# A change to a kernel

A Trainium2 kernel in raw Bass. Each change is traced through the code before it is run; then its result is given, and at the end why.

## The inputs

From the reference program:

~~~python
D_MODEL = 1024
BATCH = 1
SEQ = 256
DEPTH = 1
DEC_BATCH = 8
DEC_SEQ = 4
PAST_LEN = 2048
PAGE_SIZE = 128
D_MIX = D_MODEL
W_RWKV = D_MIX // 2
N_R = 64
H_R = W_RWKV // N_R
LORA_W = D_MODEL // 16
LORA_A = D_MODEL // 16
LORA_G = D_MODEL // 8
R_PROJ = 3 * W_RWKV + LORA_W + LORA_A + LORA_G
GN_EPS = 64e-5
W_GDN = D_MIX - W_RWKV
D_G = 128
H_G = W_GDN // D_G
GDN_CONV_DIM = 3 * W_GDN
CONV_W = 4
G_PROJ = GDN_CONV_DIM + W_GDN + 2 * H_G
P_TOT = R_PROJ + G_PROJ
GDN_CHUNK = 64
N_MEM = 256
H_X = 4
D_X = D_MODEL // H_X
N_EXPERTS = 32
TOP_K = 4
D_FF = D_MODEL
SWIGLU_LIMIT = 7.0
SWIGLU_ALPHA = 1.702
MOE_BLOCK = 128
RMS_EPS = 1e-6
kernel_name = 'hymba_rwkv7_gdn_memx_moe_step'
F32 = jnp.float32
~~~

The reference program's inputs, by name, type and shape:

~~~text
x_prompt: float32 [1, 256, 1024]
x_sample: float32 [8, 4, 1024]
mem_prompt: float32 [1, 256, 1024]
state_rwkv: float32 [1, 8, 8, 64, 64]
state_rwkv_shift: float32 [1, 8, 1792]
state_gdn: float32 [1, 8, 4, 128, 128]
state_gdn_conv: float32 [1, 8, 3, 1536]
cache_mem_k: float32 [1, 8, 256, 4, 256]
cache_mem_v: float32 [1, 8, 256, 4, 256]
norm_mix: float32 [1, 1024]
w_in: float32 [1, 1024, 3848]
mu_shift: float32 [1, 1792]
w0: float32 [1, 512]
w2_decay: float32 [1, 64, 512]
a0: float32 [1, 512]
a2_iclr: float32 [1, 64, 512]
g2_gate: float32 [1, 128, 512]
k_k: float32 [1, 512]
k_a: float32 [1, 512]
r_k: float32 [1, 8, 64]
lnx_w: float32 [1, 512]
lnx_b: float32 [1, 512]
conv_w: float32 [1, 4, 1536]
a_log: float32 [1, 4]
dt_bias: float32 [1, 4]
gdn_norm_w: float32 [1, 128]
w_out: float32 [1, 1024, 1024]
norm_cross: float32 [1, 1024]
norm_mem: float32 [1, 1024]
wq_x: float32 [1, 1024, 1024]
wk_x: float32 [1, 1024, 1024]
wv_x: float32 [1, 1024, 1024]
wo_x: float32 [1, 1024, 1024]
norm_ffn: float32 [1, 1024]
router_w: float32 [1, 1024, 32]
router_b: float32 [1, 32]
w1_e: float32 [1, 32, 1024, 2048]
b1_e: float32 [1, 32, 2048]
w2_e: float32 [1, 32, 1024, 1024]
b2_e: float32 [1, 32, 1024]
final_norm: float32 [1024]
~~~

## The kernel

This version passes the check below. Parts that the changes do not touch are left out, as marked.

~~~python
import math
from contextlib import ExitStack
import concourse.bass as bass
from concourse import mybir
F32 = mybir.dt.float32
I32 = mybir.dt.int32
ALU = mybir.AluOpType
ACT = mybir.ActivationFunctionType
AXX = mybir.AxisListType.X
P = 128
D = 1024
KC = D // P
TP, NB, TS = 256, 8, 4
NS = NB * TS
T = TP + NS
# ... lines 16 to 30 left out
NM = 256
HX, DX = 4, 256
# ... lines 33 to 55 left out
def semaphores(nc, st, prefix):
    made = []
    def make(name):
        made.append(nc.alloc_semaphore(f"{prefix}_{name}"))
        return made[-1]
    st.callback(DEAD.extend, made)
    return make
# ... lines 63 to 66 left out
        def sb(st, name, shape, dt=F32, side="left"):
            return st.enter_context(nc.sbuf_tensor(name, shape, dt, side=side))
        ps = outer.enter_context(nc.psum_tensor("ps", [P, 8, 512], F32))
# ... lines 70 to 82 left out
class Ahead:
    def __init__(self, nc, a, outer, sb):
        self.nc, self.a, self.outer, self.sb = nc, a, outer, sb
    def start(self):
        sem = semaphores(self.nc, self.outer, "ah")
# ... lines 88 to 108 left out
        self.w1_d = w1_view(self.a)
        self.w2_d = self.a["w2_e"][0].rearrange("e (p h c) n -> p h e c n", h=2, c=HK)
        self.w2_rows = self.a["w2_e"][0].rearrange("e (p c) n -> p e c n", c=KC)
    def first_experts(self, sp):
        a = self.a
        sp.dma_start(self.rw, a["router_w"][0].rearrange("(p c) e -> p c e", c=KC)).then_inc(self.rt_in, 16)
        sp.dma_start(self.gfx, a["norm_ffn"][0].rearrange("(h p c) -> p h c", h=2, c=HK)).then_inc(self.rt_in, 16)
        sp.dma_start(self.rb, a["router_b"][0].partition_broadcast(P)).then_inc(self.rt_in, 16)
        load_w1(sp, a, self, 1)
        for h in range(2):
            sp.dma_start(self.w2[:, h].unsqueeze(1), self.w2_d[:, h, 0:1]).then_inc(self.w2_in[h], 16)
        for h, w in enumerate((self.wc, self.wd)):
            sp.dma_start(w[:, :, :].unsqueeze(1), self.w1_d[h][:, 1:2]).then_inc(self.w1_in1[h], 16)
def mixer(nc, a, out, ahead, sb, ps, ident, ones, x, g8, stat, eps, kvb):
    st = ExitStack()
    with st:
        m = Tiles()
        m.v_out = semaphores(nc, st, "mv")("v_out")
        m.yT = ahead.yT
        m.kvb, m.stat = kvb, stat
        m.spare = kvb[:, KC * NM:]
        rk = ExitStack()
        with rk:
            mix_heads(nc, a, out, ahead, sb, ps, ident, ones, x, g8, eps, m, rk)
        ahead.more()
        ahead.big = kvb
        attention(nc, a, out, ahead, sb, ps, ident, ones, x, g8, stat, eps, m)
def mix_heads(nc, a, out, ahead, sb, ps, ident, ones, x, g8, eps, m, st):
    m.lvl = sb(st, "lvl", [P, 7, P])
    m.tri = sb(st, "tri", [P, P])
    m.tr64 = sb(st, "tr64", [P, 2, P])
    m.tr4 = sb(st, "tr4", [P, 2, P])
    m.stri = sb(st, "stri", [P, P])
    m.head64 = sb(st, "head64", [P, P])
    m.blk4 = sb(st, "blk4", [P, P])
# ... lines 144 to 166 left out
    keep = semaphores(nc, st, "mx")
# ... lines 168 to 171 left out
    m.stage_in, m.sst_in = (semaphores(nc, states, "st")(n) for n in ("stage_in", "sst_in"))
    m.kv = MemoryKV(nc, a, out, sb(st, "wkv", [P, MemoryKV.NW, KC, DX]), keep, ident, ps, m.hTm, *kv_views(m.kvb))
# ... lines 174 to 177 left out
    m.kv.k_tm = sb(st, "k_tm", [P, 2, 2, DX])
# ... lines 179 to 192 left out
        self.kind, self.i, self.group, self.at, self.n = kind, i, group, at, n
def pieces():
    cols, seq = [], []
    def group(c0, tiles):
        n = sum(min(P, w) for _, _, w in tiles)
        at = 0
# ... lines 199 to 201 left out
        cols.append((c0, n))
# ... lines 203 to 210 left out
def front(nc, a, out, sb, ps, ident, ones, x, g8, eps, m):
    with ExitStack() as st:
        sem = semaphores(nc, st, "in")
# ... lines 214 to 247 left out
        def load_w(eng, g):
            c0, n = cols[g]
            eng.dma_start(wst[g % NG][:, :, 0:n], w_view[:, :, c0:c0 + n]).then_inc(w_in[g % NG], 16)
# ... lines 251 to 264 left out
        pc, px, pi, av, kk, tmp = (part[:, j * PAIRS * T:(j + 1) * PAIRS * T].rearrange("p (q t) -> p q t", q=PAIRS)
                                   for part in (m.kvb, rw3) for j in range(3))
# ... lines 267 to 282 left out
        v_turned, v_kept, v_spread = sem("v_turned"), sem("v_kept"), sem("v_spread")
# ... lines 284 to 290 left out
        with nc.Block() as block:
            @block.sync
            def _(sp):
# ... lines 294 to 297 left out
                c0, n = cols[0]
                for half, done in enumerate((lead_in, w_in[0])):
                    cs = slice(KC // 2 * half, KC // 2 * half + KC // 2)
                    sp.dma_start(wst[0][:, cs, 0:n], w_view[:, cs, c0:c0 + n]).then_inc(done, 16)
# ... lines 302 to 403 left out
            def _(pe):
# ... lines 405 to 516 left out
                def turn_rows():
                    pe.wait_ge(ev, 14)
                    pe.wait_ge(mem_ok, 2)
                    pe.wait_ge(v_kept, 1)
# ... lines 521 to 532 left out
                def norms(g, b):
                    pe.wait_ge(*((v_kept, 1), (moved, 1))[g])
# ... lines 535 to 595 left out
            def _(act):
                def empty(t):
# ... lines 598 to 600 left out
                    if q.kind == "r":
# ... lines 602 to 604 left out
                        nc.scalar.copy(pr[:, t % 4, 1:1 + TP], src[:, 0:TP])
                        nc.scalar.copy(v[:, :, 1:], samples(src[:, TP:]))
                        nc.scalar.copy(v[:, :, 0], sprev[:, q.i, :])
                        nc.scalar.copy(last[:, q.i, :], src[:, TP - 1::TS]).then_inc(ev, 1)
                    elif q.kind == "ba":
                        nc.scalar.copy(ba[:, :], ps[:, b, 0:T]).then_inc(ev, 1)
                    elif q.kind == "c":
# ... lines 612 to 615 left out
                        nc.scalar.copy(pg[:, s, NJ:NJ + TP], src[:, 0:TP])
                        nc.scalar.copy(v[:, :, NJ:], samples(src[:, TP:]))
                        nc.scalar.copy(v[:, :, 0:NJ], samples(cprev[:, q.i, :]))
                        nc.scalar.copy(lastc[:, q.i, :].rearrange("p (k j) -> p k j", j=NJ),
# ... lines 620 to 646 left out
                for t in range(len(seq)):
# ... lines 648 to 675 left out
                    elif t == 10:
                        for p in pairs:
                            act.wait_ge(g_done, p + 1)
                            nc.scalar.copy(m.gate[:, p, :], ps[:, 2 + p, 0:T]).then_inc(gate_ok, 1)
# ... lines 680 to 682 left out
                    elif t == 14:
# ... lines 684 to 689 left out
                        for h in range(2):
                            r = slice(64 * h, 64 * h + 64)
                            ins = nc.scalar.copy(v_s[r, :, :, NS * h:NS * h + NS],
# ... lines 693 to 719 left out
                    elif t == 22:
# ... lines 721 to 723 left out
                        for i, b in enumerate((1, 2, 4, 5)):
                            n = min(512, R_PROJ - 512 * i)
                            ins = nc.scalar.copy(row[:, 512 * i:512 * i + n], ps[:1 + NB, b, 0:n])
# ... lines 727 to 747 left out
                for i in range(1, 3):
                    act.wait_ge(rows_t, 2 + i)
                    nc.scalar.copy(m.rowc[:(1 + NB) * NJ, 512 * i:512 * i + 512], ps[:(1 + NB) * NJ, 1 + i, :])
            @block.vector
            def _(dve):
# ... lines 753 to 916 left out
                ins.then_inc(v_kept, 1)
# ... lines 918 to 960 left out
def over(ap, n, at=1):
# ... lines 962 to 965 left out
class Inversion:
    def __init__(self, nc, ps, ident, m, sem, flats, own, mb, gmx, tinv, tinvg):
# ... lines 968 to 971 left out
        at = [mb[:, 0:U, 0, :], mb[:, U:2 * U, 0, :], gd]
# ... lines 973 to 1029 left out
        def diagonal(act):
            nc.scalar.copy(gd[low], gmx[low, :, 0, low]).then_inc(gd_ok, 1)
            nc.scalar.copy(gd[high], gmx[high, :, 0, high]).then_inc(gd_ok, 1)
        def copies(act):
            act.wait_ge(m.state_out, 16 * 8 * PAIRS)
            for kind, lv, g in order:
                if kind == "X":
                    act.wait_ge(x_done[g], lv)
                    nc.scalar.copy(xt[g], out_of((kind, lv, g))).then_inc(x_ok[g], 1)
            act.wait_ge(n_done, 1)
            nc.scalar.copy(tt[2][low], blocks(ps[:, n_bank, :])[low]).then_inc(n_ok, 1)
        def copy_p(act):
            act.wait_ge(p_done, 1)
            nc.scalar.copy(xt[2][high], blocks(ps[:, p_bank, :])[high]).then_inc(p_ok, 1)
# ... lines 1044 to 1079 left out
class MemoryKV:
    NW = 2
    def __init__(self, nc, a, a_out, w, sem, ident, ps, hTm, kT, vtm):
        self.nc, self.ident, self.ps, self.hTm, self.kT, self.vtm = nc, ident, ps, hTm, kT, vtm
        self.w = w
        self.w_in = [sem(f"kv_in{j}") for j in range(self.NW)]
        self.summed, self.kept = sem("kv_sum"), sem("kv_kept")
        self.stored = [sem(f"kv_out{j}") for j in range(2)]
        self.k_out = a_out[6][0, 0].rearrange("(i p) h d -> p i h d", p=P)
        self.v_out = a_out[7][0, 0].rearrange("(i p) h d -> p i (h d)", p=P)
        self.src = [a[n][0].rearrange("(p c) n -> p c n", c=KC) for n in ("wk_x", "wv_x")]
        self.stages = [q for j in range(HX) for q in (("k", j), ("turn", j))] + [("v", j) for j in range(HX)]
        self.other = {("turn", 0): 3, ("turn", 1): 1, ("v", 1): 5}
    def at(self, kind, j):
        return self.stages.index((kind, j))
    def load(self, sp, n):
        if n >= self.NW:
            old = n - self.NW
            sp.wait_ge(self.summed, 1 + self.at(*(("k", old) if old < HX else ("v", old - HX))))
        sp.dma_start(self.w[:, n % self.NW], self.src[n // HX][:, :, DX * (n % HX):DX * (n % HX) + DX]).then_inc(
            self.w_in[n % self.NW], 16)
    def store_k(self, sp, j):
        sp.wait_ge(self.kept, self.at("k", j) + 1)
        sp.dma_start(self.k_out[:, :, j], self.k_tm[:, j % 2]).then_inc(self.stored[j % 2], 16)
    def store_v(self, sp, done):
        sp.dma_start(self.v_out, self.vtm).then_inc(done, 16)
    def first_half(self, pe, kind, j):
        n = j + HX * (kind == "v")
        pe.wait_ge(self.w_in[n % self.NW], 16 * (n // self.NW + 1))
        before = [s for s in self.stages[:self.at(kind, j)] if self.bank(s) == self.bank((kind, j))]
        if before:
            pe.wait_ge(self.kept, self.at(*before[-1]) + 1)
        self.part(pe, kind, j, 0)
    def second_half(self, pe, kind, j):
        self.part(pe, kind, j, 1).then_inc(self.summed, 1)
    def product(self, pe, kind, j):
        self.first_half(pe, kind, j)
        self.second_half(pe, kind, j)
    def bank(self, stage):
        return self.other.get(stage, 6)
    def part(self, pe, kind, j, i):
        n = j + HX * (kind == "v")
        for c in range(KC):
            ins = self.nc.tensor.matmul(self.ps[:, self.bank((kind, j)), DX * i:DX * i + DX],
                                        self.hTm[:, c, P * i:P * i + P], self.w[:, n % self.NW, c, :],
                                        start=(c == 0), stop=(c == KC - 1))
        return ins
    def turn(self, pe, j):
        pe.wait_ge(self.kept, self.at("turn", j))
        for u in range(2):
            for i in range(2):
                n = 2 * j + u
                ins = self.nc.tensor.transpose(self.ps[:, self.bank(("turn", j)), DX * u + P * i:DX * u + P * i + P],
                                               self.k_tm[:, j % 2, i, P * u:P * u + P], self.ident[:])
        ins.then_inc(self.summed, 1)
    def take(self, act, kind, j):
        act.wait_ge(self.summed, self.at(kind, j) + 1)
        src = self.ps[:, self.bank((kind, j)), :]
        if kind == "turn":
            ins = self.nc.scalar.copy(self.kT[:, 2 * j:2 * j + 2, :].rearrange("p n m -> p (n m)"), src)
        else:
            if kind == "k" and j >= 2:
                act.wait_ge(self.stored[j % 2], 16 * (j // 2))
            dst = self.k_tm[:, j % 2] if kind == "k" else self.vtm[:, :, DX * j:DX * j + DX]
            ins = self.nc.scalar.copy(dst, src.rearrange("p (i n) -> p i n", i=2))
        ins.then_inc(self.kept, 1)
def sample_step(nc, a, out, st, room, rows, ps, ident, ones, m):
    sem = semaphores(nc, st, "sa")
    kv, sst, mst, stage = m.kv, m.sst, m.mst, m.stage_c
    mb = room.take(2, 2, P)
    mk = room.take(2, 2, P)
    gmx = room.take(2, P)
    dt = room.take(P)
    dtm = room.take(2, P)
    gb = room.take(P)
    tmt = room.take(2, 2, P)
    kvs = room.take(2, P)
    tinv, ati = (room.take(3, P) for _ in range(2))
    scr = room.take(9 * P)
    sct, stt, sxt = (scr[:, 3 * P * j:3 * P * j + 3 * P].rearrange("p (u t) -> p u t", u=3) for j in range(3))
    vm = scr[:, 0:2 * NB * NR].rearrange("p (q b v) -> p q b v", q=2, b=NB)
    ks_c = room.take(2, P)
    gvs = room.take(P)
    arm = [m.yT[:, :, :].rearrange("p c t -> p (c t)")[:, 0:NB * 260], room.take(NB * 260)]
# ... lines 1164 to 1166 left out
    zg1 = room.take(DG)
    rr = room.take(2, NR)
    un = room.take(2, NR)
    r0 = room.take(DG)
    ug = room.take(DG)
# ... lines 1172 to 1177 left out
    kept, picked, back = sem("kept"), sem("picked"), sem("back")
# ... lines 1179 to 1209 left out
    def products(pe):
# ... lines 1211 to 1226 left out
        kv.product(pe, "k", 0)
# ... lines 1228 to 1243 left out
        kv.product(pe, "k", 1)
# ... lines 1245 to 1247 left out
        pe.wait_ge(kept, PAIRS)
        pe.wait_ge(kv.kept, kv.at("turn", 0) + 1)
# ... lines 1250 to 1278 left out
        kv.product(pe, "k", 2)
# ... lines 1280 to 1288 left out
        pe.wait_ge(kv.kept, kv.at("turn", 1) + 1)
# ... lines 1290 to 1310 left out
        kv.product(pe, "k", 3)
# ... lines 1312 to 1314 left out
    def updates(dve):
# ... lines 1316 to 1356 left out
        for p in range(PAIRS):
            nc.vector.transpose(mst[:, p].rearrange("p b v -> p (b v)"),
                                stage[:, p].rearrange("p b k -> p (b k)")).then_inc(kept, 1)
# ... lines 1360 to 1406 left out
    def copies(act):
# ... lines 1408 to 1410 left out
        nc.scalar.copy(stt[:, :, :].rearrange("p u t -> p (u t)"), ps[:, 7, 0:3 * P]).then_inc(t_ok, 1)
        kv.take(act, "k", 0)
        act.wait_ge(x_done, 1)
        nc.scalar.copy(sxt[:, :, :].rearrange("p u t -> p (u t)"), ps[:, 3, 0:3 * P]).then_inc(x_ok, 1)
        kv.take(act, "turn", 0)
        rows.powers(act)
        kv.take(act, "k", 1)
        act.wait_ge(small, 3)
        nc.scalar.activation(zg1[:, :], ps[:, 5, 0:DG], ACT.Copy, scale=m.sc[:, S_EG, 8:9]).then_inc(zg_ok, 1)
        kv.take(act, "turn", 1)
        kv.take(act, "k", 2)
# ... lines 1422 to 1426 left out
        kv.take(act, "turn", 2)
        kv.take(act, "k", 3)
        kv.take(act, "turn", 3)
# ... lines 1430 to 1433 left out
class DecayRows:
    def __init__(self, nc, ps, ones, m, sem):
        NG = 2 * HG
        gb = m.rs[:, :].rearrange("p (u t) -> p u t", u=NG)
        part = [(slice(0, 6), m.rowc[:, :].rearrange("p (u j t) -> p u j t", u=6, j=2)),
# ... lines 1439 to 1441 left out
        def of(u, j):
            v = part[0][1][:, u] if u < 6 else part[1][1][:, u - 6]
# ... lines 1444 to 1466 left out
        def powers(act):
            act.wait_ge(drop_ok, 2)
            for _, v in part:
                nc.scalar.activation(v[:, :, 1, :], v[:, :, 1, :], ACT.Exp).then_inc(pow_ok, 1)
        def masks(dve):
# ... lines 1472 to 1477 left out
            for us, v in part:
                nc.vector.tensor_tensor(v[:, :, 1, :], v[:, :, 1, :], over(m.tri[:], us.stop - us.start),
                                        ALU.mult).then_inc(mask_ok, 1)
        def pair(u):
            v = part[0][1][:, u:u + 2] if u < 6 else part[1][1][:, u - 6:u - 4]
# ... lines 1483 to 1485 left out
class Room:
    def __init__(self, ap):
        self.ap, self.at = ap, 0
    def take(self, *shape):
        n = math.prod(shape)
        v = self.ap[:, self.at:self.at + n]
        self.at += n
        if len(shape) == 1:
            return v
        axes = "abc"[:len(shape)]
        return v.rearrange(f"p ({' '.join(axes)}) -> p {' '.join(axes)}", **dict(zip(axes[1:], shape[1:])))
def states_and_chunks(nc, a, out, sb, ps, ident, ones, m):
    with ExitStack() as st:
        sem = semaphores(nc, st, "pc")
# ... lines 1500 to 1532 left out
        free = {0: (s.gst_ok, 2), 1: (s.gst_ok, 2), 5: (s.gst_ok, 3), 7: (s.gst_ok, 3), 2: (s.gst_ok, 4), 3: (s.gst_ok, 4),
                6: (m.kv.kept, 1 + m.kv.at("turn", HX - 1))}
# ... lines 1535 to 1540 left out
        def products(pe):
# ... lines 1542 to 1578 left out
            m.kv.product(pe, "v", 0)
# ... lines 1580 to 1599 left out
        def keep_turns(act):
            def turn(q):
                act.wait_ge(pe_done, order.index(q) + 1)
                b = ps[:, bank[q], :]
                for h in range(HG):
# ... lines 1605 to 1608 left out
                    elif q[0] == "vt":
                        ins = nc.scalar.copy(vt[:, u, :], b[:, P * h:P * h + P])
                if q[0] in ("bt", "at"):
                    dst = be_tm if q[0] == "bt" else ka_tm
                    ins = nc.scalar.copy(dst[:, 8 * q[1]:8 * q[1] + 8, :].rearrange("p u d -> p (u d)"), b)
# ... lines 1614 to 1621 left out
            m.kv.take(act, "v", 0)
# ... lines 1623 to 1634 left out
        ks_done, w_done, o_done, s_done = (sem(n) for n in ("ks_done", "w_done", "o_done", "s_done"))
# ... lines 1636 to 1685 left out
        def new_rr(act, c):
            act.wait_ge(r_done, c + 1)
            nc.scalar.copy(flat(rr), ps[:, 0, 0:256]).then_inc(r_ok, 1)
        with nc.Block() as block:
# ... lines 1690 to 1706 left out
            def _(pe):
                s.products(pe)
                products(pe)
                inv.levels(pe, (m.kv.kept, 1 + m.kv.at("v", 0)))
# ... lines 1711 to 1719 left out
                for c in range(1, NCR):
# ... lines 1721 to 1730 left out
                    if c % 2:
# ... lines 1732 to 1734 left out
                        each(lambda h: [(ps[:, 7, P * h:P * h + P], gmx[:, 4 * i + h, 1, :], ug[:, h, :])], o_done)
# ... lines 1736 to 1751 left out
            def _(act):
# ... lines 1753 to 1757 left out
                for c in range(NCR):
# ... lines 1759 to 1766 left out
                    if c == 1:
                        act.wait_ge(o_done, 1)
                        nc.scalar.copy(flat(m.y_g[:, 0:4, :]), ps[:, 7, :]).then_inc(o_ok, 1)
                    act.wait_ge(y_done, c + 1)
                    nc.scalar.copy(flat(m.y_r[:, PAIRS * c:PAIRS * c + PAIRS, :]), ps[:, 2, 0:256]).then_inc(y_ok, 1)
                act.wait_ge(last_done, 1)
                nc.scalar.copy(flat(m.last_r), ps[:, 5, 0:256])
            @block.vector
            def _(dve):
# ... lines 1776 to 1780 left out
                for c in range(NCR):
# ... lines 1782 to 1803 left out
                    if c % 2:
# ... lines 1805 to 1807 left out
                        else:
# ... lines 1809 to 1812 left out
                            dve.wait_ge(o_done, 2)
                            dve.wait_ge(qs_ok, 1)
                            nc.vector.tensor_tensor(flat(m.y_g[:, 4:8, :]), ps[:, 7, :], flat(qs), ALU.add)
def read_out(nc, out, sb, ps, ident, eps, m, ahead):
    with ExitStack() as st:
        sem = semaphores(nc, st, "ro")
# ... lines 1819 to 1822 left out
        zeroed, v_ok, root, spread, turned, kept = (sem(n) for n in ("zeroed", "var", "root", "spread", "turned", "kept"))
# ... lines 1824 to 1827 left out
        with nc.Block() as block:
            @block.sync
            def _(sp):
# ... lines 1831 to 1835 left out
                sp.wait_ge(m.state_out, 16 * 8 * PAIRS)
                sp.wait_ge(m.rowc_out, 32)
                for s in m.kv.stored:
                    sp.wait_ge(s, 16 * HX // 2)
            @block.gpsimd
            def _(pool):
                nc.gpsimd.memset(ye[:, :, :], 0.0).then_inc(zeroed, 1)
                zero_dead(nc, st)
            @block.scalar
            def _(act):
                act.wait_ge(v_ok, 1)
                nc.scalar.activation(mom[:, 2, :], mom[:, 1, :], ACT.Sqrt, bias=eps[:, 1:2], scale=1.0 / NR).then_inc(
                    root, 1)
                m.kv.take(act, "v", 1)
# ... lines 1850 to 1857 stand in the diff
                d.step(dve, nc.vector.tensor_scalar(mom[:, 0, :], mom[:, 0, :], 1.0 / NR, None, ALU.mult))
                d.step(dve, nc.vector.tensor_tensor(y[:, :, :], y[:, :, :], over(mom[:, 0, :], NR, 2), ALU.subtract))
                d.step(dve, nc.vector.tensor_tensor(sqr, y[:, :, :], y[:, :, :], ALU.mult))
                nc.vector.tensor_reduce(mom[:, 1, :], sqr, AXX, ALU.add).then_inc(v_ok, 1)
                dve.wait_ge(v_ok, 1)
                d.step(dve, nc.vector.tensor_tensor(sqg, g[:, :, :], g[:, :, :], ALU.mult))
                nc.vector.tensor_reduce(mom[:, 3, 0:9], sqg, AXX, ALU.add).then_inc(v_ok, 1)
                dve.wait_ge(root, 1)
                d.step(dve, nc.vector.reciprocal(mom[:, 2, :], mom[:, 2, :]))
                dve.wait_ge(zeroed, 1)
                nc.vector.tensor_tensor(y[:, 0:16, :], y[:, 0:16, :], over(mom[:, 2, 0:16], NR, 2), ALU.mult).then_inc(
                    spread, 1)
                for q in range(4):
                    r, h = slice(NS * q, NS * q + NS), q % 2
# ... lines 1872 to 1885 left out
                for p in range(PAIRS):
                    for h in range(2):
                        r = slice(64 * h, 64 * h + 64)
                        c0 = P * (p // 2) + 64 * (p % 2) + NS * h
                        ins = scaled(r, p, slice(TP, T), ps[r, 4, c0:c0 + NS])
# ... lines 1891 to 1902 left out
            def _(pe):
                m.kv.product(pe, "v", 1)
                m.kv.first_half(pe, "v", 2)
                pe.wait_ge(spread, 1)
                for p in range(PAIRS):
                    for c in range(NCR):
                        for h in range(2):
                            r = slice(64 * h, 64 * h + 64)
                            ins = nc.tensor.matmul(ps[r, p, CR * c:CR * c + CR], y[r, PAIRS * c + p, :], ident[r, r],
                                                   start=True, stop=True)
                    ins.then_inc(turned, 1)
                m.kv.second_half(pe, "v", 2)
                pe.wait_ge(spread, 2)
                for p2 in range(2):
                    nc.tensor.transpose(ps[:, 4, P * p2:P * p2 + P], ye[:, p2, :], ident[:])
                pe.wait_ge(gok, 1)
                pe.wait_ge(m.kv.kept, m.kv.at("v", 1) + 1)
                nc.tensor.transpose(ps[:, 4, 2 * P:3 * P], g[:, 8, :], ident[:]).then_inc(turned, 1)
                for i in range(2):
                    for h in range(HG):
                        ins = nc.tensor.transpose(ps[:, 5 + 2 * i, P * h:P * h + P], g[:, 4 * i + h, :], ident[:])
                    ins.then_inc(turned, 1)
                m.kv.product(pe, "v", 3)
def attention(nc, a, out, ahead, sb, ps, ident, ones, x, g8, stat, eps, m):
    with ExitStack() as st:
        sem = semaphores(nc, st, "at")
        oT = ahead.oT = sb(ahead.outer, "oT", [P, KC, T])
        with ExitStack() as s0:
            yT = hT = m.yT
            kT, vtm = m.kv.kT, m.kv.vtm
            wout, wq = ahead.wa, ahead.wb
            part = sb(s0, "out_p", [P, DX])
            qT = sb(s0, "qT", [P, KC, T])
            rstd = sb(s0, "x_rstd", [P, 3])
            rep4 = sb(s0, "x_rep4", [NS, 4, NS])
            junk = oT[:, :, :].rearrange("p c t -> p (c t)")
            qm = sb(s0, "qm", [P, KC, NB, NS])
            cache = Cache(nc, a, sb, s0, ahead.wb)
            with ExitStack() as s1:
                sem = semaphores(nc, s1, "q")
                turned, sq_ok, rep_ok, rep_done, root_ok = (
                    [sem(f"turned{i}") for i in range(3)], sem("sq"), sem("rep_ok"), sem("rep"), sem("root"))
                kept0, kept_s, kept1 = sem("kept0"), sem("kept_s"), [sem("kept1_v"), sem("kept1_a")]
                by_dve = KC // 2
                summed = sem("q_sum")
                out_done, part_ok, added = sem("out_done"), sem("part_ok"), sem("added")
                tiles = [(i, half) for i in range(2) for half in range(2)]
                def turned_at(i, c):
                    t0, n = TILES[i]
                    b, at = (7, NS * c) if i == 2 else (2 * i + c // 4, P * (c % 4))
                    return ps[:, b, at:at + n]
                with nc.Block() as block:
                    @block.gpsimd
                    def _(pool):
                        nc.gpsimd.memset(qm[:, :, :, :], 0.0)
                        zero_dead(nc, st)
# ... lines 1959 to 1964 stand in the diff
                        sp.wait_ge(out_done, 6)
                        ahead.halves(sp, ahead.wa, "wo_x", ahead.wo_in)
                        sp.wait_ge(m.v_out, 16)
                    @block.tensor
                    def _(pe):
                        def prompt(k):
                            i, half = tiles[k]
                            pe.wait_ge(ahead.out_in[half], 16)
                            for c in range(KC):
                                ins = nc.tensor.matmul(ps[:, k, :], yT[:, c, P * i:P * i + P],
                                                       wout[:, c, 512 * half:512 * half + 512], start=(c == 0),
                                                       stop=(c == KC - 1))
                            ins.then_inc(out_done, 1)
                        def turn(i):
                            n = TILES[i][1]
                            for c in range(KC):
                                nc.tensor.transpose(turned_at(i, c), x[:n, i, c::KC], ident[:n, :n]).then_inc(turned[i], 1)
                        prompt(0)
                        prompt(1)
                        for c in range(KC):
                            for j in range(4):
                                ins = nc.tensor.matmul(ps[NS * j:NS * j + NS, 4, 0:DX], yT[:, c, TP:T],
                                                       wout[:, c, DX * j:DX * j + DX], start=(c == 0), stop=(c == KC - 1),
                                                       tile_position=(0, NS * j))
# ... lines 1989 to 1994 stand in the diff
                        ins.then_inc(out_done, 1)
                        prompt(3)
                        pe.wait_ge(added, 2)
                        turn(0)
                        pe.wait_ge(added, 4)
                        turn(2)
                        pe.wait_ge(added, 5)
                        turn(1)
                        pe.wait_ge(ahead.wq_in, 16)
                        pe.wait_ge(kept0, 4)
                        for n in range(KC):
                            if n == 2:
                                pe.wait_ge(rep_ok, 1)
                                pe.wait_ge(sq_ok, 3)
# ... lines 2009 to 2017 left out
                                        pe.wait_ge(kept1[0], 1)
                                    if c >= by_dve:
                                        pe.wait_ge(kept1[1], c - by_dve + 1)
                                ins = nc.tensor.matmul(ps[:, n, 0:T], wq[:, c, P * n:P * n + P], hT[:, c, :],
                                                       start=(c == 0), stop=(c == KC - 1))
                            ins.then_inc(summed, 1)
                    @block.scalar
                    def _(act):
                        def square(k, i):
                            n = TILES[i][1]
                            nc.scalar.activation(junk[:n, D * (k % 2):D * (k % 2) + D], x[:n, i, :], ACT.Square,
                                                 accum_out=stat[:n, i, 0:1]).then_inc(sq_ok, 1)
                        def keep(i, c, done):
                            t0, n = TILES[i]
# ... lines 2032 to 2037 stand in the diff
                        square(0, 0)
                        act.wait_ge(added, 4)
                        square(1, 2)
                        for c in range(KC):
                            keep(0, c, kept0)
                        for c in range(by_dve, KC):
                            keep(1, c, kept1[1])
                        act.wait_ge(sq_ok, 1)
                        square(2, 1)
                        act.wait_ge(rep_done, 1)
                        nc.scalar.activation(rstd[:, 2:3], ps[:, 7, 0:1], ACT.Sqrt, bias=eps[:, 0:1],
                                             scale=1.0 / D).then_inc(root_ok, 1)
                        act.wait_ge(sq_ok, 3)
                        nc.scalar.activation(rstd[:, 0:2], stat[:, 0:2, 0], ACT.Sqrt, bias=eps[:, 0:1],
                                             scale=1.0 / D).then_inc(root_ok, 1)
                        for n in range(KC):
                            act.wait_ge(summed, n + 1)
                            nc.scalar.mul(qT[:, n, :], ps[:, n, 0:T], DX ** -0.5)
# ... lines 2056 to 2083 left out
            attend(nc, sb, ps, ident, qT, kT, vtm, oT, rstd, hT, qm, cache)
        ahead.experts()
def attend(nc, sb, ps, ident, qT, kT, v, oT, rstd, hT, qm, cache):
    with ExitStack() as st:
        sem = semaphores(nc, st, "ax")
        pr = sb(st, "probs", [P, 8, NM])
        pT = sb(st, "probsT", [P, HX, 2, TP])
        mx = sb(st, "pa_mx", [P, 3, 8])
        kbT = sb(st, "kbT", [P, 2, KC, NM])
        pm = hT[:, :, :].rearrange("p c t -> p (c t)")[:, 0:2 * NB * P].rearrange("p (m b t) -> p m b t", m=2, b=NB)
        spr = sb(st, "s_probs", [P, NM])
        os_ = sb(st, "s_o", [P, NM])
        smx = sb(st, "sx_mx", [P, 3])
        s_done, mx_ok, e_ok, n_ok, p_turned, t_ok, o_done, d = (
            sem(n) for n in ("scores", "max", "exp", "norm", "p_turned", "t_ok", "o_done", "chain"))
        zeroed, q_ok, turned, kt_v, kt_a, ss_done, smx_ok, se_ok, sp_ok, pt_done, pm_ok, so_done, so_ok, ot_done = (
# ... lines 2100 to 2106 stand in the diff
                nc.gpsimd.memset(pm[:, :, :, :], 0.0).then_inc(zeroed, 1)
            @block.sync
            def _(sp):
                for b in range(5, NB):
                    cache.load_k(sp, b)
                cache.load_v(sp, 0)
                for b in range(1, NB):
                    sp.wait_ge(turned, 4 * b if b < 6 else 4 * (b - 6) + 24)
                    cache.load_v(sp, b)
            @block.tensor
            def _(pe):
                def prompt_scores(h):
                    for i in range(2):
                        for dc in range(2):
                            ins = nc.tensor.matmul(ps[:, h, NM * i:NM * i + NM], qT[:, 2 * h + dc, P * i:P * i + P],
                                                   kT[:, 2 * h + dc, :], start=(dc == 0), stop=(dc == 1))
# ... lines 2123 to 2136 left out
                def scores(b):
                    pe.wait_ge(kt_v, 2 * b + 2)
                    pe.wait_ge(kt_a, 2 * b + 2)
                    for dc in range(2):
                        for h in range(HX):
                            n, r = 2 * h + dc, slice(NS * h, NS * h + NS)
                            ins = nc.tensor.matmul(ps[r, 7, 0:NM], qm[:, n, b, :], kbT[:, b % 2, n, :],
                                                   start=(b == 0 and dc == 0), stop=(b == NB - 1 and dc == 1),
# ... lines 2145 to 2155 left out
                scores(1)
                for h in range(HX):
                    pe.wait_ge(n_ok, h + 1)
                    for mt in range(2):
                        for i in range(2):
                            ins = nc.tensor.transpose(ps[:, h, NM * mt + P * i:NM * mt + P * i + P],
                                                      pr[:, 2 * h + i, P * mt:P * mt + P], ident[:])
                    ins.then_inc(p_turned, 1)
                for b in range(3, NB):
                    turn_k(b)
                    scores(b - 1)
                scores(NB - 1)
                def prompt_out(h, dcs=range(2)):
                    pe.wait_ge(t_ok, h + 1)
# ... lines 2170 to 2176 stand in the diff
                prompt_out(1).then_inc(o_done, 1)
                pe.wait_ge(t_ok, HX)
                pe.wait_ge(sp_ok, 1)
                for mt in range(2):
                    ins = nc.tensor.transpose(ps[:, 1, P * mt:P * mt + P], spr[:, P * mt:P * mt + P], ident[:])
                ins.then_inc(pt_done, 1)
                prompt_out(2).then_inc(o_done, 1)
                pe.wait_ge(pm_ok, 1)
                for b in range(NB):
                    vb, w = cache.v_at(b)
                    pe.wait_ge(*w)
                    for mt in range(2):
                        for h in range(HX):
                            r = slice(NS * h, NS * h + NS)
                            ins = nc.tensor.matmul(ps[r, 2, 0:DX], pm[:, mt, b, r], vb[:, mt, DX * h:DX * h + DX],
# ... lines 2192 to 2198 stand in the diff
                ins.then_inc(ot_done, 1)
                prompt_out(3, range(1, 2)).then_inc(o_done, 1)
            def take(eng, copy, b, odd, done):
                for q in range(odd, 4, 2):
                    eng.wait_ge(turned, 4 * b + q + 1)
                    if b >= 2:
                        eng.wait_ge(ss_done, b - 1)
                    copy(kbT[:, b % 2, 2 * q:2 * q + 2, :].rearrange("p n m -> p (n m)"),
                         ps[:, 4 + (4 * b + q) % 3, :]).then_inc(done, 1)
            @block.vector
            def _(dve):
                def largest(h):
                    dve.wait_ge(s_done, h + 1)
                    ch.step(dve, nc.vector.tensor_reduce(mx[:, 0, 2 * h:2 * h + 2],
# ... lines 2213 to 2221 left out
                def keys(b):
                    take(dve, nc.vector.tensor_copy, b, 0, kt_v)
# ... lines 2224 to 2237 left out
                for h in range(HX):
# ... lines 2239 to 2250 left out
                for b in range(NB):
                    ins = nc.vector.tensor_copy(
                        pm[:, :, b, :].rearrange("p m (h t) -> p m h t", h=HX)[:, :, :, TS * b:TS * b + TS],
                        ps[:, 1, 0:256].rearrange("p (m h t) -> p m h t", m=2, h=HX)[:, :, :, TS * b:TS * b + TS])
                ins.then_inc(pm_ok, 1)
                dve.wait_ge(ot_done, 1)
                for dc in range(2):
                    nc.vector.tensor_copy(oT[:, dc::2, TP:], ps[:, 3, P * dc:P * dc + P].rearrange(
                        "p (h t) -> p h t", h=HX))
            @block.scalar
            def _(act):
                def power(h):
                    act.wait_ge(mx_ok, h + 1)
                    for u in (2 * h, 2 * h + 1):
                        nc.scalar.activation(pr[:, u, :], ps[:, h, NM * (u % 2):NM * (u % 2) + NM], ACT.Exp,
                                             bias=mx[:, 0, u:u + 1], scale=rstd[:, u % 2:u % 2 + 1],
                                             accum_out=mx[:, 1, u:u + 1]).then_inc(e_ok, 1)
                def keys(b):
                    take(act, nc.scalar.copy, b, 1, kt_a)
                power(0)
                power(1)
                keys(0)
                power(2)
                power(3)
                for b in range(1, NB):
                    keys(b)
# ... lines 2277 to 2288 stand in the diff
        own = sb(st, "kvc", [P, 5, 2, D])
        self.slots = [own[:, j] for j in range(5)] + [wb[:, 2 * j:2 * j + 2, :] for j in range(4)]
        self.slot_in = [sem(f"in{j}") for j in range(9)]
        self.kd = a["cache_mem_k"][0].rearrange("b (i p) h d -> b p i (h d)", p=P)
        self.vd = a["cache_mem_v"][0].rearrange("b (i p) h d -> b p i (h d)", p=P)
    def load_k(self, sp, b):
        sp.dma_start(self.slots[b], self.kd[b]).then_inc(self.slot_in[b], 16)
    def load_v(self, sp, b):
        j = (NB + b) % 9
        sp.dma_start(self.slots[j], self.vd[b]).then_inc(self.slot_in[j], 16)
    def k_at(self, b):
        return self.slots[b], (self.slot_in[b], 16)
    def v_at(self, b):
# ... lines 2302 to 2304 left out
HK = 4
# ... lines 2306 to 2313 left out
def experts(nc, a, out, ahead, sb, ps, ident, ones, x, g8, stat, eps):
    with ExitStack() as st:
        sem = semaphores(nc, st, "mo")
# ... lines 2317 to 2321 left out
        oT = ahead.oT
        early, later = (t[:, :, :].rearrange("p c t -> p (c t)") for t in (ahead.yT, oT))
        h_tm = early[:, 0:2 * D].rearrange("p (i d) -> p i d", i=2)
        part = early[:, 2 * D:2 * D + DX]
# ... lines 2326 to 2362 left out
        gf, gf4, fy4 = w1[1][0][:, 0, 0:D], w1[1][0][:, 1, 0:DX], w1[1][0][:, 1, DX:2 * DX]
# ... lines 2364 to 2370 left out
        last_bank = (6, 3, 0)
# ... lines 2372 to 2376 left out
        def unit(t, part):
            if t < 14:
                return 3 * t + part
            return UNITS - 6 + (2 * (t - 14) + part if part < 2 else 4 + t - 14)
# ... lines 2381 to 2439 left out
        with ExitStack() as rt:
            sem = semaphores(nc, rt, "rt")
# ... lines 2442 to 2482 left out
            with nc.Block() as block:
                @block.sync
                def _(sp):
# ... lines 2486 to 2497 left out
                    def next_w1(k, s, parted=False):
                        e = expert(k + 2)
                        for h in range(2):
                            parts = early_parts(s, h) if parted else []
                            cs = slice(parts[-1].stop if parts else 0, HK)
                            for at, part in enumerate(parts):
                                sp.wait_ge(part_done, parts_before(s, h) + at + 1)
                                sp.dma_start(w1[s % 2][h][:, part].unsqueeze(1),
                                             w1_d[h][:, e, part]).then_inc(part_in[s % 2][h], 16)
# ... lines 2507 to 2530 left out
                    def first_half(e, t, h):
                        u = unit(t, h)
                        for cs, done in pieces(lead1_in[t, h] if t >= LATE else None):
                            sp.dma_start(as_w1(u)[:, cs].unsqueeze(1), w1_d[h][:, e, cs]).then_inc(
                                done or slot_in[u % 5], 16)
                    for t in range(13):
# ... lines 2537 to 2544 left out
                        for h in range(2):
                            sp.wait_ge((w1_done, w2_done)[h], k + 1)
                            first_half(e, t + 2, h)
# ... lines 2548 to 2550 left out
                    first_half(e, 15, 0)
                    load_b1(sp, e, 1)
                    sp.wait_ge(w1_done, k + 1)
                    first_half(e, 15, 1)
# ... lines 2555 to 2567 left out
                    for j in range(4):
                        sp.dma_start(gf4[NS * j:NS * j + NS, :], fn[DX * j:DX * j + DX].partition_broadcast(NS)).then_inc(
                            gf_in, 16)
                    for at, i in enumerate(ends[:2]):
# ... lines 2572 to 2574 left out
                        else:
                            dst = out[1].rearrange("b t d -> (b t) d")
                            for j in range(4):
                                sp.dma_start(dst[:, DX * j:DX * j + DX], fy4[NS * j:NS * j + NS, :]).then_inc(stored, 16)
# ... lines 2579 to 2595 left out
                def _(pe):
                    def project(k, cs=range(KC)):
                        i, half = halves[k]
                        pe.wait_ge(ahead.wo_in[half], 16)
                        for c in cs:
                            ins = nc.tensor.matmul(ps[:, k, :], oT[:, c, P * i:P * i + P],
# ... lines 2602 to 2638 left out
                    def route():
                        project(0).then_inc(summed, 1)
                        project(1).then_inc(summed, 1)
                        for c in range(KC):
                            for j in range(4):
                                ins = nc.tensor.matmul(ps[NS * j:NS * j + NS, 4, 0:DX], oT[:, c, TP:T],
                                                       wo[:, c, DX * j:DX * j + DX], start=(c == 0), stop=(c == KC - 1),
# ... lines 2646 to 2649 left out
                        for j in range(4):
                            ins = nc.tensor.matmul(ps[:NS, 5 + j // 2, DX * (j % 2):DX * (j % 2) + DX],
                                                   ident[:, NS * j:NS * j + NS], part, start=True, stop=True)
# ... lines 2653 to 2658 left out
                        for j, r in enumerate(quarter):
                            ins = nc.tensor.matmul(ps[r, 5, 0:DX], ident[:NS, :NS], x[:NS, 2, DX * j:DX * j + DX], start=True,
# ... lines 2661 to 2717 left out
                    def combine(i, b):
                        if i == 2:
                            for j in (0, 2, 1, 3):
                                r = slice(CAP * (j // 2), CAP * (j // 2) + CAP)
                                ins = nc.tensor.matmul(ps[NS * j:NS * j + NS, b, 0:DX], gT[r, 2, NS * j:NS * j + NS],
                                                       y[r, DX * (j % 2):DX * (j % 2) + DX], start=True, stop=True,
# ... lines 2724 to 2729 left out
                    def weights(j, o, s, t):
# ... lines 2731 to 2734 left out
                        u = [unit(t, part) for part in range(3)]
# ... lines 2736 to 2765 left out
                    def late_part(o, s, t, xe, wu, b, h, ok):
                        c0 = 0
                        if o == 0 and 2 <= s < 2 + PARTED:
                            pe.wait_ge(part_in[s % 2][h], 16 * len(early_parts(s - 2, h)))
                        if o == 0 and s < PARTED:
                            pe.wait_ge(*ok)
                            for part in early_parts(s, h):
                                first_part(xe, wu, b, h, range(part.start, part.stop)).then_inc(part_done, 1)
                            return first_part(xe, wu, b, h, range(part.stop, HK))
                        if t is not None and t >= LATE:
                            pe.wait_ge(lead1_in[t, h], 16)
                            c0 = HK // 2
                            first_part(xe, wu, b, h, range(c0))
                        pe.wait_ge(*ok)
                        return first_part(xe, wu, b, h, range(c0, HK))
# ... lines 2781 to 2824 left out
                    def late_second(t, wd, actT, b, h, ok):
                        c0 = 0
                        if (t, h) in lead2_in:
                            pe.wait_ge(lead2_in[t, h], 16)
                            c0 = HK // 2
                            second_part(wd, actT, b, h, range(c0))
                        pe.wait_ge(*ok)
                        return second_part(wd, actT, b, h, range(c0, HK))
# ... lines 2833 to 2880 left out
                    for i in (0, 2, 1):
                        combine(i, last_bank[i])
# ... lines 2883 to 2887 left out
                def _(act):
# ... lines 2889 to 2896 left out
                    nc.scalar.copy(part, ps[:, 4, 0:DX]).then_inc(part_ok, 1)
# ... lines 2898 to 2912 left out
                    nc.scalar.activation(hs, ps[:, 5, 0:DX].rearrange("p (m c) -> p c m", c=HK), ACT.Copy,
# ... lines 2914 to 2928 left out
                    nc.scalar.copy(mrep, over(mask, 4, 2)).then_inc(m_ok, 1)
                    act.wait_ge(ranked, 2)
                    nc.scalar.copy(xs, ps[:, 5, 0:DX]).then_inc(xs_in, 1)
# ... lines 2932 to 2935 left out
                    nc.scalar.copy(gT[sides[0], :, :].rearrange("p i t -> p (i t)"), ps[sides[0], 2, 0:3 * P])
                    nc.scalar.copy(gT[sides[1], :, :].rearrange("p i t -> p (i t)"), ps[sides[1], 2, 0:3 * P]).then_inc(gt_ok, 1)
# ... lines 2938 to 2940 left out
                    def keep_act(k, dst, b=5):
                        act.wait_ge(at_done, k + 1)
                        nc.scalar.copy(dst, ps[:, b, :].rearrange("p (c n) -> p c n", c=HK)).then_inc(at_ok, 1)
# ... lines 2944 to 2988 left out
                def _(dve):
                    def add(i, b, done=None):
                        v, w = ((xs, ps[:, b, 0:DX]) if i == 2 else
# ... lines 2992 to 3187 left out
                    for at, i in enumerate(ends):
                        dve.wait_ge(cmb_done, 24 * more + 73 + at)
                        add(i, last_bank[i], ended)
# ... lines 3191 to 3202 left out
_OUTS = [(1, TP, D), (NB, TS, D),
         (1, 1, HR, NR, NR), (1, 1, R_PROJ), (1, 1, HG, DG, DG), (1, 1, CW - 1, CONV),
         (1, 1, NM, HX, DX), (1, 1, NM, HX, DX),
# ... lines 3206 to 3212 left out
    arrays, ins, outs = {}, {}, []
# ... lines 3214 to 3216 left out
        ins[name] = nc.dram_tensor(f"in_{name}_dram", arr.shape, _mybir.dt.from_np(arr.dtype),
                                   kind="ExternalInput").ap()
# ... lines 3219 to 3223 left out
~~~

## The check

Each version is built for the chip and then run in the instruction-level simulator with its race detector on. The run must end, and the outputs must be finite and agree with the reference within bounds. A version can fail by a data race, a semaphore race, a deadlock, NaN or inf, wrong values, a read of memory that it has not written, or a refusal by the build. The simulator fills memory that was never written with NaN and refuses most reads of bytes that still belong to an earlier tile.

## Change 1, to the kernel above

~~~diff
--- before.py
+++ after.py
@@ -1850,8 +1850,7 @@
                 act.wait_ge(v_ok, 2)
                 nc.scalar.activation(mom[:, 3, 0:9], mom[:, 3, 0:9], ACT.Sqrt, bias=eps[:, 0:1],
                                      scale=1.0 / DG).then_inc(root, 1)
-                for j in range(2, HX):
-                    m.kv.take(act, "v", j)
+                m.kv.take(act, "v", 2)
             @block.vector
             def _(dve):
                 d.step(dve, nc.vector.tensor_reduce(mom[:, 0, :], y[:, :, :], AXX, ALU.add))
@@ -1959,6 +1958,7 @@
                     @block.sync
                     def _(sp):
                         ahead.whole(sp, wq, "wq_x", ahead.wq_in)
+                        sp.wait_ge(m.kv.kept, m.kv.at("v", 3) + 1)
                         m.kv.store_v(sp, m.v_out)
                         for b in range(5):
                             cache.load_k(sp, b)
@@ -1989,6 +1989,7 @@
                         ins.then_inc(out_done, 1)
                         prompt(2)
                         pe.wait_ge(part_ok, 1)
+                        pe.wait_ge(m.kv.kept, m.kv.at("v", 3) + 1)
                         for j in range(4):
                             ins = nc.tensor.matmul(ps[:NS, 5 + j // 2, DX * (j % 2):DX * (j % 2) + DX],
                                                    ident[:, NS * j:NS * j + NS], part[:, :], start=True, stop=True)
@@ -2032,6 +2033,7 @@
                             act.wait_ge(turned[i], 4 * (c // 4) + 4)
                             nc.scalar.activation(hT[:, c, t0:t0 + n], turned_at(i, c), ACT.Copy,
                                                  scale=g8[:, 1, c:c + 1]).then_inc(done, 1)
+                        m.kv.take(act, "v", 3)
                         act.wait_ge(out_done, 3)
                         nc.scalar.copy(part[:, :], ps[:, 4, 0:DX]).then_inc(part_ok, 1)
                         act.wait_ge(added, 2)
@@ -2100,7 +2102,7 @@
             sem(n) for n in ("zeroed", "q_ok", "turned", "kt_v", "kt_a", "ss_done", "smx_ok", "se_ok", "sp_ok", "pt_done",
                              "pm_ok", "so_done", "so_ok", "ot_done"))
         ch = Count(d)
-        out_bank = (4, 5, 6, 0)
+        out_bank, last_bank = (4, 5, 6), (0, 1)
         with nc.Block() as block:
             @block.gpsimd
             def _(pool):
@@ -2170,7 +2172,8 @@
                     for dc in dcs:
                         for mt in range(2):
                             c0 = DX * h + P * dc
-                            ins = nc.tensor.matmul(ps[:, out_bank[h], TP * dc:TP * dc + TP], v[:, mt, c0:c0 + P],
+                            b = last_bank[dc] if h == HX - 1 else out_bank[h]
+                            ins = nc.tensor.matmul(ps[:, b, TP * dc:TP * dc + TP], v[:, mt, c0:c0 + P],
                                                    pT[:, h, mt, :], start=(mt == 0), stop=(mt == 1))
                     return ins
                 prompt_out(0).then_inc(o_done, 1)
@@ -2192,7 +2195,7 @@
                                                    start=(b == 0 and mt == 0), stop=(b == NB - 1 and mt == 1),
                                                    tile_position=(0, NS * h))
                 ins.then_inc(so_done, 1)
-                prompt_out(3, range(1))
+                prompt_out(3, range(1)).then_inc(o_done, 1)
                 pe.wait_ge(so_ok, 1)
                 for dc in range(2):
                     ins = nc.tensor.transpose(ps[:, 3, P * dc:P * dc + P], os_[:, P * dc:P * dc + P], ident[:])
@@ -2277,12 +2280,14 @@
                 act.wait_ge(smx_ok, 1)
                 nc.scalar.activation(spr[:, :], ps[:, 7, 0:NM], ACT.Exp, bias=smx[:, 0:1], scale=rstd[:, 2:3],
                                      accum_out=smx[:, 1:2]).then_inc(se_ok, 1)
-                for h in range(HX):
-                    if h == HX - 1:
-                        act.wait_ge(so_done, 1)
-                        nc.scalar.copy(os_[:, :], ps[:, 2, 0:DX]).then_inc(so_ok, 1)
+                for h in range(HX - 1):
                     act.wait_ge(o_done, h + 1)
                     nc.scalar.copy(oT[:, 2 * h:2 * h + 2, 0:TP], ps[:, out_bank[h], :].rearrange("p (c t) -> p c t", c=2))
+                act.wait_ge(so_done, 1)
+                nc.scalar.copy(os_[:, :], ps[:, 2, 0:DX]).then_inc(so_ok, 1)
+                for dc in range(2):
+                    act.wait_ge(o_done, HX + dc)
+                    nc.scalar.copy(oT[:, 2 * HX - 2 + dc, 0:TP], ps[:, last_bank[dc], TP * dc:TP * dc + TP])
 class Cache:
     def __init__(self, nc, a, sb, st, wb):
         sem = semaphores(nc, st, "ca")
~~~

### Trace

1. The diff, hunk by hunk.
 - read_out, scalar: `for j in range(2, HX)` becomes `m.kv.take(act, "v", 2)`; the take of ("v", 3) leaves this block (bank 6, `vtm`, `summed`, `kept`).
 - attention, sync: adds `sp.wait_ge(m.kv.kept, m.kv.at("v", 3) + 1)` before `store_v`.
 - attention, tensor: adds the same wait before the products into banks 5 and 6.
 - attention, scalar: adds `m.kv.take(act, "v", 3)` as the first work (PSUM bank 6 to `vtm`, wait on `summed`, increment of `kept`).
 - attend: `out_bank` becomes three banks plus `last_bank = (0, 1)`.
 - attend, prompt_out: the bank of head 3 depends on `dc`.
 - attend, tensor: `prompt_out(3, range(1))` now increments `o_done`.
 - attend, scalar: copies of heads 0 to 2, then `os_`, then head 3 in two copies waiting on `o_done` 4 and 5.

2. Counts of the memory stages. `stages` is k0, turn0, k1, turn1, k2, turn2, k3, turn3 (indices 0 to 7), then v0 to v3 (8 to 11). `at("v", 3)` is 11, so the take waits `summed` >= 12 and the new waits ask `kept` >= 12. Each stage increments `summed` once and `kept` once, so takes through v2 leave `kept` at 11 and the moved take makes it 12. The numbers agree.

3. Does read_out still finish without the v3 take? PE ends with `m.kv.product(pe, "v", 3)`. Bank 6 was last used by v2 (v1 is in bank 5), so `first_half` waits `kept` >= 11, given by `m.kv.take(act, "v", 2)`. That take needs `summed` 11 from `second_half(pe, "v", 2)`, which comes earlier in PE order. No cycle. The load slot is 7 % 2 = 1 and its wait on `w_in` is unchanged.

4. Does bank 6 stay untouched until the moved take has read it? In the attention block `prompt(0)`, `prompt(1)`, `prompt(2)` write banks 0, 1 and 2, and the sample product writes bank 4. The products over `part` go to `5 + j // 2`, banks 5 and 6, and now follow `pe.wait_ge(m.kv.kept, m.kv.at("v", 3) + 1)`. That increment sits on the copy itself, which the Trainium skill's PSUM page gives as the completion signal. The bank is protected as long as the semaphore means what it says.

5. `vtm` memory. It comes from `kv_views(m.kvb)`, and `kvb` is an argument of `mixer`, so it outlives `rk`. `store_v` follows the `kept` wait, and `m.v_out` is waited at the end of the same SP stream. The bytes are live; what remains is the life of the semaphores.

6. Who owns `kept` and `summed`? In `mix_heads`, `keep = semaphores(nc, st, "mx")`, and `MemoryKV(..., keep, ...)` makes `self.summed, self.kept = sem("kv_sum"), sem("kv_kept")`. The `st` of `mix_heads` is the `rk` passed by `mix_heads(nc, a, out, ahead, sb, ps, ident, ones, x, g8, eps, m, rk)`. `semaphores` registers `st.callback(DEAD.extend, made)`. When `with rk:` ends, `kv_kept` and `kv_sum` therefore go onto `DEAD`. Only after that are `ahead.more()` and `attention(...)` called. Both semaphores are dead before the attention block is built.

7. What does the attention block do with dead semaphores? Its gpsimd stream is `nc.gpsimd.memset(qm[:, :, :, :], 0.0)` followed by `zero_dead(nc, st)`. The body of `zero_dead` is left out; its name and the `DEAD` list say that it zeroes the listed semaphores. Between the memset and that call no wait on `m.kv.kept` is printed, and the pool hunk is not touched by the diff. In the same block ACT waits `summed` >= 12 and increments `kept`, while SP and PE wait `kept` >= 12.

8. Could `zero_dead` have run on these two earlier, or be ordered after the waits? Within read_out the call `zero_dead(nc, st)` is issued while `rk` is open, so the two are not yet in `DEAD`. If an unseen block in `ahead.more()` cleared them before attention, the values would start at 0, `summed` >= 12 would never hold and the block would hang. Otherwise the clear belongs to the attention block, and the engines there are separate instruction streams that only semaphores order. SP also has `ahead.whole(...)` before its wait, and PE has three prompts and the sample product before its own.

9. Trip through the block. At entry `summed` is 12 and `kept` is 11. ACT reads `summed` and starts the copy of 512 columns; GpSimd runs the memset over 8 * 8 * 32 = 2048 elements per partition, then the clear. On a schedule where the clear comes last, all waits pass. Where the clear of `kept` lands after ACT's increment but before PE reaches its wait (PE first runs `prompt(0)`, `prompt(1)`, the sample product, `prompt(2)`, and waits for `out_in` loads and `part_ok`), `kept` is 0 and PE waits for ever. PE arrives late, so the hang is a real schedule. Either way a clear is unordered with waits and with an increment of the same semaphore.

10. Contrast with `m.v_out`. It is made by `semaphores(nc, st, "mv")("v_out")` on the mixer's own stack, which is still open during attention, so `store_v(sp, m.v_out)` is not touched by the clear. That closes `v_out` but leaves `kept` and `summed` as found.

11. The attend hunks. `o_done` counts 1, 2, 3 for heads 0 to 2, then 4 for head 3 `dc` 0, and 5 for `dc` 1. ACT waits 1, 2, 3, then `so_done`, then `HX + dc` = 4 and 5. PE waits `so_ok` after the `dc` 0 product; ACT reaches `os_` needing only `o_done` 3 and `so_done` 1, both earlier in PE order. No cycle.

12. Banks in attend. Head 3 `dc` 1 writes bank 1, columns 256 to 511. Bank 1 held the transposed `spr` in columns 0 to 255, read by the DVE copies into `pm`; PE passed `pe.wait_ge(pm_ok, 1)` before this. ACT's read of bank 0 can overlap PE's write of bank 1: different banks, no collision. The read `TP * dc:TP * dc + TP` matches the write, and `oT[:, 2 * HX - 2 + dc, 0:TP]` gives chunks 6 and 7. These hunks close.

13. Weighing. The bank-6 and count arithmetic is right, and the attend part holds. The moved take and its two waits use semaphores whose scope has ended, in the block whose GpSimd stream zeroes the dead ones. The missing order exists on every schedule and is met by the race detector at the first clear against wait or increment; a hang on PE or SP is the consequence on some schedules and the second candidate. The forecast is a semaphore race, with the unseen body of `zero_dead` as the main doubt.

Verdict before the run: it fails with a semaphore race (chance of passing: 6 in 100).

### Result

The version failed with a semaphore race.

~~~text
SemaphoreRace: Pool (I-3836) clears semaphore 109:mx_kv_sum from 12 to 0 and is not ordered after Activation (I-4044)'s wait for it >= 12, which this update can make false again: on hardware the wait may pass before that, after it, or never.
~~~

## Trying a fix

Step 6 found it: `mx_kv_sum`, semaphore 109, dies with `rk`. Pool's I-3836 is the clear of step 7, Activation's I-4044 the moved take's wait for 12. `kv_kept` has the same short life. Both need the mixer's stack, like `v_out`.

~~~diff
--- before.py
+++ after.py
@@ -124,5 +124,6 @@
     with st:
         m = Tiles()
-        m.v_out = semaphores(nc, st, "mv")("v_out")
+        lasting = semaphores(nc, st, "mv")
+        m.v_out, m.kv_sum, m.kv_kept = (lasting(n) for n in ("v_out", "kv_sum", "kv_kept"))
         m.yT = ahead.yT
         m.kvb, m.stat = kvb, stat
@@ -172,4 +173,5 @@
     m.stage_in, m.sst_in = (semaphores(nc, states, "st")(n) for n in ("stage_in", "sst_in"))
     m.kv = MemoryKV(nc, a, out, sb(st, "wkv", [P, MemoryKV.NW, KC, DX]), keep, ident, ps, m.hTm, *kv_views(m.kvb))
+    m.kv.summed, m.kv.kept = m.kv_sum, m.kv_kept
     m.stage_c = sb(states, "stage_c", [P, PAIRS, NB, NR], side="right")
     front(nc, a, out, sb, ps, ident, ones, x, g8, eps, m)
@@ -1084,5 +1086,4 @@
         self.w = w
         self.w_in = [sem(f"kv_in{j}") for j in range(self.NW)]
-        self.summed, self.kept = sem("kv_sum"), sem("kv_kept")
         self.stored = [sem(f"kv_out{j}") for j in range(2)]
         self.k_out = a_out[6][0, 0].rearrange("(i p) h d -> p i h d", p=P)
~~~

The mixer's stack closes after `attention`, so the clear in the attention block should no longer touch either semaphore, and the counts of 12 stay reachable. `kv_in` and `kv_out` are last waited for in `read_out` and may die with `rk`. Two more semaphores live through attention, which could strain the supply. The left-out body of `zero_dead` and a second fault hidden behind this one remain the doubts; the printed bank order holds. Chance of passing: 83 in 100.

The patched version passed the check.

The run confirms that giving both semaphores the mixer's stack cures the race and that no second fault shows in this check. The moved take, its two waits and the attend hunks stay as change 1 set them, with no added order. Two semaphores live longer, and the supply held. The passing run does not test the `attend` hunks alone.

## Why change 1 failed

The deciding rule, from the message, is that a clear must be ordered after every wait it can make false. In the kernel before change 1, the take of v0 stood in `states_and_chunks` and those of v1 to v3 in `read_out`, all inside `rk`, so no wait on either semaphore came after its death.

A chip could be harmed: a clear that lands before ACT's wait can leave it waiting for ever, as the message says. No chip run is shown.

The trace in hindsight. The forecast was right, and step 6 decided it. The message confirms the 12 that steps 2 and 9 counted for `summed`. It shows that Pool does clear the dead semaphore, which step 7 could only read from the name of `zero_dead`. It also rules out step 8's alternative of a clear finished before attention, since it says that the wait may pass before the clear. Step 9 illustrates the hang with `kept`; the reported pair is `summed` and ACT's wait, which step 9 also covers. The second candidate, a hang, was not seen in a run; the patched version removes its cause. Its pass agrees with the counts of step 2 and the bank order of steps 4 and 12.

To carry over. When a wait or increment is moved into a later block, check which stack owns its semaphore and whether that stack has closed, so that a clear of dead semaphores in the new block can run beside it.
